# A change to a kernel

A Trainium2 kernel in Tile. Each change is traced through the code before it is run; then its result is given, and at the end why.

## The inputs

From the reference program:

~~~python
D_MODEL = 1024
BATCH = 1
SEQ = 1024
DEPTH = 1
CHUNK = 64
Q_BLOCK = 128
SB_HEADS = 16
SB_HEAD_DIM = D_MODEL // SB_HEADS
SB_WIDTH = SB_HEADS * SB_HEAD_DIM
CONV_WIDTH = D_MODEL
CONV_K = 3
N_BRANCH = 2
FFN_HIDDEN = -(-8 * D_MODEL // (3 * 256)) * 256
IN_WIDTH = 3 * SB_WIDTH + 3 * CONV_WIDTH + N_BRANCH * D_MODEL
EPS = 1e-6
kernel_name = "stickbreak_shortconv_griffin_adaln_block"
_drawn_inputs = setup_inputs
def setup_inputs(seed: int = 0) -> dict:
    key = jax.random.key(seed)
    ks = jax.random.split(key, 18)
    f32 = jnp.float32
    def nrm(k, shape, fan_in):
        return jax.random.normal(k, shape, f32) * (fan_in ** -0.5)
    def gain(k, shape):
        return 1.0 + 0.02 * jax.random.normal(k, shape, f32)
    return {
        "x": jax.random.normal(ks[0], (BATCH, SEQ, D_MODEL), f32),
        "c": jax.random.normal(ks[1], (BATCH, D_MODEL), f32),
        "ada_w": nrm(ks[2], (DEPTH, D_MODEL, 6 * D_MODEL), D_MODEL),
        "ada_b": 0.02 * jax.random.normal(ks[3], (DEPTH, 6 * D_MODEL), f32),
        "ln1_g": gain(ks[4], (DEPTH, D_MODEL)),
        "w_in": nrm(ks[5], (DEPTH, D_MODEL, IN_WIDTH), D_MODEL),
        "q_norm_g": gain(ks[6], (DEPTH, SB_HEAD_DIM)),
        "k_norm_g": gain(ks[7], (DEPTH, SB_HEAD_DIM)),
        "conv_w": nrm(ks[8], (DEPTH, CONV_K, CONV_WIDTH), CONV_K),
        "w_branch_a": nrm(ks[9], (DEPTH, SB_WIDTH, D_MODEL), SB_WIDTH),
        "w_branch_b": nrm(ks[10], (DEPTH, CONV_WIDTH, D_MODEL), CONV_WIDTH),
        "w_out": nrm(ks[11], (DEPTH, D_MODEL, D_MODEL), D_MODEL),
        "ln2_g": gain(ks[12], (DEPTH, D_MODEL)),
        "w_ffn_gate": nrm(ks[13], (DEPTH, D_MODEL, FFN_HIDDEN), D_MODEL),
        "w_ffn_up": nrm(ks[14], (DEPTH, D_MODEL, FFN_HIDDEN), D_MODEL),
        "w_ffn_down": nrm(ks[15], (DEPTH, FFN_HIDDEN, D_MODEL), FFN_HIDDEN),
    }
def setup_inputs(seed=0):
    import zlib
    import numpy as np
    out = dict(_drawn_inputs(seed))
    spreads = {}
    factors = {'ln1_g': 2.738, 'q_norm_g': 8.0, 'k_norm_g': 8.0, 'ln2_g': 5.273}
    for name, (base, spread) in spreads.items():
        noise = np.random.default_rng([zlib.crc32(name.encode()), seed]).standard_normal(out[name].shape)
        drawn = base * np.exp(spread * noise) if base else spread * noise
        out[name] = __import__('jax').numpy.asarray(drawn.astype(out[name].dtype))
    for name, factor in factors.items():
        out[name] = (out[name] * factor).astype(out[name].dtype)
    return out
~~~

## The kernel

This version passes the check below. Parts that the changes do not touch are left out, as marked.

~~~python
from contextlib import ExitStack
import numpy as np
import concourse.bass as bass
import concourse.tile as tile
from concourse import mybir
from concourse.masks import make_identity
F32 = mybir.dt.float32
F32R = mybir.dt.float32r
AF = mybir.ActivationFunctionType
ALU = mybir.AluOpType
AX = mybir.AxisListType
PSUM = bass.MemoryType.PSUM
DRAM = bass.MemoryType.DRAM
P = 128
T = 1024
D = 1024
KT = D // P
H = 16
DH = 64
HID = 2816
NWARM = 8
SECS = (2, 4, 3, 5)
NH = HID // P
EPS = 1e-6
def block_kernel(tc, x, x_t, cols, ada_1, ada_2, ada_row, w_qkv, w_cg, w_a, w_b, w_o, w_g, w_u, w_d, out):
    nc = tc.nc
    st = ExitStack()
    const = st.enter_context(tc.tile_pool(name="const", bufs=1, reuse_waits="tile"))
    bigp = st.enter_context(tc.tile_pool(name="bigp", bufs=1, reuse_waits="tile"))
    drp = st.enter_context(tc.tile_pool(name="drp", bufs=1, space=DRAM))
    uid = [0]
    def nm(s):
        uid[0] += 1
        return f"{s}_{uid[0]}"
    def big():
        return bigp.tile([P, KT, 512], F32R, tag="big", bufs=4, name=nm("big"))
    wps = [None, 0, 0]
    def open_w(name, nraw, n):
        es = ExitStack()
        wps[:] = [es.enter_context(tc.tile_pool(name=name, bufs=1, reuse_waits="tile")), nraw, n]
        return es
    def load_w(src):
        wp, nraw, bufs = wps
        raw = wp.tile([P, 1024], F32, tag="raw", bufs=nraw, name=nm("raw"))
        nc.sync.dma_start(raw, src)
        hi = wp.tile([P, 1024], F32R, tag="whi", bufs=bufs, name=nm("whi"))
        lo = wp.tile([P, 1024], F32R, tag="wlo", bufs=bufs, name=nm("wlo"))
        nc.scalar.activation(hi, raw, AF.Copy)
        nc.vector.tensor_tensor(out=lo, in0=raw, in1=hi.bitcast(F32), op=ALU.subtract)
        return hi, lo
    d_q = [drp.tile([KT, P, T], F32, name=f"d_q{e}") for e in range(2)]
    d_k = [drp.tile([KT, P, T], F32, name=f"d_k{e}") for e in range(2)]
    d_v = drp.tile([H, P, KT, P], F32, name="d_v")
    d_yb = [[drp.tile([P, KT, 512], F32, name=f"d_yb{e}{n}") for n in range(2)] for e in range(2)]
    d_ya = [[drp.tile([P, KT, 512], F32, name=f"d_ya{e}{n}") for n in range(2)] for e in range(2)]
    d_sga = drp.tile([KT, P, T], F32, name="d_sga")
    d_sgb = drp.tile([KT, P, T], F32, name="d_sgb")
    d_mb = drp.tile([KT, P, T], F32, name="d_mb")
    d_g = [drp.tile([P, D], F32, name=f"d_g{e}") for e in range(2)]
    d_x1 = drp.tile([KT, P, D], F32, name="d_x1")
    dm = const.tile([P, D], F32, name="dm")
    nc.gpsimd.memset(dm, 0.0)
    ident = dm[:, D - P:]
    make_identity(nc, ident)
    ones = const.tile([P, P], F32, name="ones")
    nc.vector.memset(ones, 1.0)
    nhalf = const.tile([P, 8], F32, name="nhalf")
    nc.vector.memset(nhalf, -0.5)
    cst = const.tile([P, 82], F32, name="cst")
# ... lines 70 to 73 left out
    qgc, kgc = cst[:, 80:81], cst[:, 81:82]
    nc.vector.tensor_scalar(out=qgc, in0=qgc, scalar1=0.125, scalar2=None, op0=ALU.mult)
    mod = const.tile([P, 4, 8], F32, name="mod")
    rqs = ExitStack()
    rqp = rqs.enter_context(tc.tile_pool(name="rqp", bufs=1, side="right", reuse_waits="tile"))
    rq = rqp.tile([P, 2, 8, H], F32, name="rq")
    def rstd_of(ss, scale, pool, w, r=None, eng=nc.gpsimd):
        m = pool.tile([P, 8], F32, tag="rs_m", bufs=3, name=nm("rs_m"))
        if r is None:
            r = pool.tile([P, 8], F32, tag="rs_r", bufs=3, name=nm("rs_r"))[:, :w]
        eng.tensor_scalar(out=m[:, :w], in0=ss, scalar1=scale, scalar2=EPS, op0=ALU.mult, op1=ALU.add)
        nc.gpsimd.tensor_tensor(out=r, in0=m[:, :w], in1=nhalf[:, :w], op=ALU.pow)
        return r
    psA = ExitStack()
    pps = psA.enter_context(tc.tile_pool(name="psA", bufs=1, space=PSUM, reuse_waits="tile"))
    def ps_pj():
        return pps.tile([P, 512], F32, tag="pj", bufs=5, name=nm("pj"))
    def ps_tr():
        return pps.tile([P, 512], F32, tag="tr", bufs=2, name=nm("tr"))
    def ps_md():
        return pps.tile([P, 512], F32, tag="md", bufs=1, name=nm("md"))
    sw = open_w("wpa", 3, 6)
    def in_order(i0):
        prev = {}
        for i in nc.cur_bb.bb.instructions[i0:]:
            if i.engine in prev:
                tc.add_manual_dep(i, prev[i.engine].name,
                                  mybir.DependencyInfo(mybir.DependencyClass.NoSync, mybir.DependencyReason.DATA),
                                  reason="in_order")
            prev[i.engine] = i
    i0 = len(nc.cur_bb.bb.instructions)
    s1 = ExitStack()
    sp = s1.enter_context(tc.tile_pool(name="start", bufs=1, reuse_waits="tile"))
    csig = const.tile([P, 8], F32, name="csig")
    nc.scalar.activation(csig, ct, AF.Sigmoid)
    ca = const.tile([P, 8], F32, name="ca")
    nc.vector.tensor_tensor(out=ca, in0=ct, in1=csig, op=ALU.mult)
    xt = sp.tile([P, KT, T], F32, name="xt")
    sqb = bigp.tile([P, 4, T], F32, tag="big", bufs=4, name=nm("sqb"))
    adb = bigp.tile([P, 2, KT, 256], F32, tag="big", bufs=4, name=nm("adb"))
    for k in range(KT):
        nc.sync.dma_start(xt[:, k, :], x_t[k])
    wq = []
    MC0, MC, MS, NS1, NM = 3, 2, 4, 2, 2
    ads = []
    def load_ada(e):
        ad = adb[:, e] if e < 2 else sp.tile([P, KT, 256], F32, tag="ada", bufs=3, name=nm("ada"))
        nc.sync.dma_start(ad, ada_1[e])
        ads.append(ad)
    def load_wq(qt):
        wp, nraw, bufs = wps
        raw = wp.tile([P, 1024], F32, tag="raw", bufs=nraw, name=nm("raw"))
        nc.sync.dma_start(raw, w_qkv[0, qt])
        hi = wp.tile([P, 1024], F32R, tag="whi", bufs=bufs, name=nm("whi"))
        lo = wp.tile([P, 1024], F32R, tag="wlo", bufs=bufs, name=nm("wlo"))
        wraw.append(raw)
        wq.append((hi, lo))
    wraw = []
    def split_wq(k):
        cs = slice(k % 2 * 512, k % 2 * 512 + 512)
        hi, lo = wq[k // 2]
        nc.scalar.activation(hi[:, cs], wraw[k // 2][:, cs], AF.Copy)
        nc.gpsimd.tensor_tensor(out=lo[:, cs], in0=wraw[k // 2][:, cs], in1=hi[:, cs].bitcast(F32), op=ALU.subtract)
# ... lines 137 to 140 left out
    a1 = const.tile([P, 8], F32, name="a1")
    def mod_sums(e):
        ad = ads[e]
        acc = sp.tile([P, 256], F32, tag="acc", bufs=2, name=nm("acc"))
        accs[e] = acc
        nc.vector.tensor_scalar(out=acc, in0=ad[:, 0, :], scalar1=ca[:, 0:1], scalar2=None, op0=ALU.mult)
        yield
        for k in range(1, KT):
            nc.vector.scalar_tensor_tensor(out=acc, in0=ad[:, k, :], scalar=ca[:, k:k + 1], in1=acc,
                                           op0=ALU.mult, op1=ALU.add)
            yield
    accs = {}
    def mod_end(e):
        acc = accs.pop(e)
        ps = ps_md()
        for j in range(2):
            nc.tensor.matmul(ps[:, j:j + 1], acc[:, j * P:(j + 1) * P], ones[:, 0:1], start=True, stop=True)
        nc.vector.tensor_tensor(out=mod[:, 0:2, e], in0=ps[:, :2], in1=acol[:, 0:2, e], op=ALU.add)
        nc.vector.scalar_tensor_tensor(out=a1[:, e:e + 1], in0=mod[:, 1, e:e + 1], scalar=1.0,
                                       in1=ln1[:, e:e + 1], op0=ALU.add, op1=ALU.mult)
# ... lines 161 to 179 left out
    def bcast(n):
        for i in range(4):
            nc.tensor.matmul(rsp[n][:, i * P:(i + 1) * P], rts[n][:, i:i + 1].broadcast_to([P, P]), ident,
                             start=True, stop=True)
    rs = sp.tile([P, T], F32, name="rs")
    hh = [big() for n in range(2)]
    hl = [big() for n in range(2)]
    def mod_cols(m, acc, k0, kn):
        ps = ps_md()
        for j in range(kn):
            nc.tensor.matmul(ps[:, j:j + 1], acc[:, j * P:(j + 1) * P], ones[:, 0:1], start=True, stop=True)
        nc.vector.tensor_tensor(out=mod[:, m, k0:k0 + kn], in0=ps[:, :kn], in1=acol[:, m, k0:k0 + kn], op=ALU.add)
    def norm_x(k, n):
        src = xt[:, k, n * 512:(n + 1) * 512]
        nc.vector.tensor_tensor(out=src, in0=src, in1=rs[:, n * 512:(n + 1) * 512] if k else rsp[n], op=ALU.mult)
    def make_h(k, n):
        src = xt[:, k, n * 512:(n + 1) * 512]
        nc.scalar.activation(src, src, AF.Identity, scale=a1[:, k:k + 1], bias=mod[:, 0, k:k + 1])
        nc.scalar.activation(hh[n][:, k, :], src, AF.Copy)
        nc.gpsimd.tensor_tensor(out=hl[n][:, k, :], in0=src, in1=hh[n][:, k, :].bitcast(F32), op=ALU.subtract)
    def mm_tok(ps, i, w, k0, k1, parts=(0, 1, 2)):
        n, t0 = i // 4, (i % 4) * P
        for k in range(k0, k1):
            wh = w[k // 2][0][:, (k % 2) * 512:(k % 2) * 512 + 512]
            wl = w[k // 2][1][:, (k % 2) * 512:(k % 2) * 512 + 512]
            sh = hh[n][:, k, t0:t0 + P]
            sl = hl[n][:, k, t0:t0 + P]
            for q, (a, b) in enumerate(((sh, wh), (sh, wl), (sl, wh))):
                if q in parts:
                    nc.tensor.matmul(ps, a, b, start=(k == 0 and q == 0), stop=(k == KT - 1 and q == 2))
    NPRE = 7
    for _ in ms0:
        pass
    def sums(k):
        ms = mod_sums(k)
        for j in range(8):
            next(ms)
            if j in (3, 5):
                norm_x(k, j // 4)
            yield
# ... lines 220 to 229 left out
    for n in range(2):
        nc.scalar.activation(rs[:, n * 512:(n + 1) * 512], rsp[n], AF.Copy)
    make_h(0, 1)
    NPRE = 7
    pss = [ps_pj() for i in range(5)] + [ps_tr() for i in range(2)]
    def real(k, i0, i1):
        for parts in ((0,), (1,), (2,)):
            for i in range(i0, i1):
                mm_tok(pss[i], i, wq, k, k + 1, parts)
    for _ in ms:
        pass
    for k in range(KT - 1):
        if k + 2 < KT:
            ms = sums(k + 2)
            for j in range(MS):
                next(ms)
        mc = MC if k else MC0
        real(k, 0, mc)
        split_wq(k + 1)
# ... lines 249 to 252 left out
        for _ in ms:
            pass
        if k + 4 < KT:
            load_ada(k + 4)
            if k % 2 == 0:
                load_wq(k // 2 + 2)
    in_order(i0)
    s1.close()
    s2 = ExitStack()
    ap = s2.enter_context(tc.tile_pool(name="pha", bufs=1, reuse_waits="tile"))
    def mods_later():
        for sec in SECS:
            acc = ap.tile([P, D], F32, tag="macc", bufs=2, name=nm("macc"))
            for k in range(8):
                ad = ap.tile([P, D], F32, tag="mada", bufs=2, name=nm("mada"))
                nc.scalar.dma_start(ad, ada_2[SECS.index(sec), k])
                if k == 0:
                    nc.vector.tensor_scalar(out=acc, in0=ad, scalar1=ca[:, k:k + 1], scalar2=None, op0=ALU.mult)
                else:
                    nc.vector.scalar_tensor_tensor(out=acc, in0=ad, scalar=ca[:, k:k + 1], in1=acc,
                                                   op0=ALU.mult, op1=ALU.add)
                yield
            yield
            yield
            if sec in (3, 4):
                mod_cols(sec - 1, acc, 0, 8)
            else:
                e = 0 if sec == 2 else 1
                gb_ = ap.tile([P, D], F32, tag="mgb", bufs=1, name=nm("mgb"))
                nc.scalar.dma_start(gb_, ada_row[e:e + 1, :].broadcast_to([P, D]))
                for n in range(2):
                    ps = ps_md()
                    nc.tensor.matmul(ps, ones, acc[:, n * 512:(n + 1) * 512], start=True, stop=True)
                    nc.vector.tensor_tensor(out=gb_[:, n * 512:(n + 1) * 512], in0=ps,
                                            in1=gb_[:, n * 512:(n + 1) * 512], op=ALU.add)
                nc.scalar.dma_start(d_g[e], gb_)
            yield
    ml = mods_later()
    def finish_qk(ps, i, ch, is_k):
        sq = ap.tile([P, 512], F32, tag="qsq", bufs=2, name=nm("qsq"))
        nc.scalar.activation(sq, ps, AF.Square)
        ss = ap.tile([P, 8], F32, tag="qss", bufs=3, name=nm("qss"))
        nc.vector.tensor_reduce(out=ss, in_=sq.rearrange("p (h d) -> p h d", d=DH), op=ALU.add, axis=AX.X)
        qn = ap.tile([P, 512], F32, tag="qn", bufs=3, name=nm("qn"))
        if is_k:
            r = rstd_of(ss, 1.0 / DH, ap, 8)
            nc.vector.tensor_tensor(out=qn.rearrange("p (h d) -> p h d", d=DH),
                                    in0=ps.rearrange("p (h d) -> p h d", d=DH),
                                    in1=r.unsqueeze(2).broadcast_to([P, 8, DH]), op=ALU.mult)
        else:
            nc.scalar.activation(qn, ps, AF.Copy)
            rstd_of(ss, 1.0 / DH, ap, 8, rq[:, 0, i, 8 * ch:8 * ch + 8])
            nc.gpsimd.tensor_scalar(out=rq[:, 1, i, 8 * ch:8 * ch + 8], in0=rq[:, 0, i, 8 * ch:8 * ch + 8],
                                    scalar1=-1.0, scalar2=None, op0=ALU.mult)
        yield
        tr = ps_tr()
        for j in range(4):
            nc.tensor.transpose(tr[:, j * P:(j + 1) * P], qn[:, j * P:(j + 1) * P], ident)
        g = kgc if is_k else qgc
        dst = d_k if is_k else d_q
        hi = ap.tile([P, 512], F32R, tag="qhi", bufs=3, name=nm("qhi"))
        lo = ap.tile([P, 512], F32R, tag="qlo", bufs=3, name=nm("qlo"))
        nc.scalar.activation(hi, tr, AF.Identity, scale=g)
        nc.vector.scalar_tensor_tensor(out=lo, in0=tr, scalar=g, in1=hi.bitcast(F32), op0=ALU.mult, op1=ALU.subtract)
        for e, t in ((0, hi), (1, lo)):
            nc.scalar.dma_start(dst[e][4 * ch:4 * ch + 4, :, i * P:(i + 1) * P].rearrange("j p t -> p j t"),
                                t.rearrange("p (j t) -> p j t", j=4).bitcast(F32))
    def finish_v(ps, i, ch):
        vs = ap.tile([P, 8, P], F32R, tag="vs", bufs=2, name=nm("vs"))
        pv = ps.rearrange("p (h d) -> p h d", d=DH)
        nc.scalar.activation(vs[:, :, :DH], pv, AF.Copy)
        nc.vector.tensor_tensor(out=vs[:, :, DH:], in0=pv, in1=vs[:, :, :DH].bitcast(F32), op=ALU.subtract)
        nc.scalar.dma_start(d_v[8 * ch:8 * ch + 8, :, i, :].rearrange("h p d -> p h d"), vs.bitcast(F32))
    tails = []
    for cc in range(6):
        kind, ch = cc // 2, cc % 2
        w = wq if cc == 0 else [load_w(w_qkv[cc, j]) for j in range(4)]
        for i in ((5, 6, 0, 1, 2, 3, 4, 7) if cc == 0 else range(8)):
            if cc == 0 and i < NPRE:
                ps = pss[i]
                mm_tok(ps, i, w, 7, 8)
            else:
                ps = ps_pj()
                mm_tok(ps, i, w, 0, 8)
            while len(tails) >= 2:
                next(tails.pop(0), None)
            if kind < 2:
                tails.append(finish_qk(ps, i, ch, kind == 1))
                next(tails[-1])
            else:
                finish_v(ps, i, ch)
            if cc > 0:
                next(ml, None)
    for tl in tails:
        next(tl, None)
    for _ in ml:
        pass
    s2.close()
    sw.close()
    psA.close()
    psB = ExitStack()
    pps = psB.enter_context(tc.tile_pool(name="psB", bufs=1, space=PSUM, reuse_waits="tile"))
    sw = open_w("wpb", 2, 3)
    fpool = ExitStack()
    fp = fpool.enter_context(tc.tile_pool(name="phf", bufs=1, reuse_waits="tile"))
    fqpool = ExitStack()
    fq = fqpool.enter_context(tc.tile_pool(name="phg", bufs=1, reuse_waits="tile"))
    s3 = ExitStack()
    bp = s3.enter_context(tc.tile_pool(name="phb", bufs=1, reuse_waits="tile"))
    NPT = 3
    pts = [bp.tile([P, D + 1], F32, name=f"pt{j}") for j in range(NPT)]
    for pt in pts:
        nc.gpsimd.memset(pt[:, D:D + 1], 0.0)
    def att_load(h):
        pr, e0 = h // 2, (h % 2) * DH
        if e0 == 0:
            skl = bp.tile([P, T], F32R, tag="skl", bufs=1, name=nm("skl"))
            nc.sync.dma_start(skl.bitcast(F32), d_k[1][pr])
            hd["skl"] = skl
        sqt = bp.tile([P, T], F32R, tag="sq", bufs=2, name=nm("sqt"))
        skh = bp.tile([P, T], F32R, tag="skh", bufs=2, name=nm("skh"))
        vt = bp.tile([P, KT, P], F32R, tag="vt", bufs=2, name=nm("vt"))
        for e in range(2):
            r0 = e * DH if e0 == 0 else DH - e * DH
            nc.sync.dma_start(sqt[r0:r0 + DH].bitcast(F32), d_q[e][pr, e0:e0 + DH, :])
            nc.sync.dma_start(skh[e * DH:(e + 1) * DH].bitcast(F32), d_k[0][pr, e0:e0 + DH, :])
        nc.sync.dma_start(vt.bitcast(F32), d_v[h])
        hd[h] = (sqt, skh, hd["skl"], vt)
    hd = {}
    ats = {}
    sgs = {}
    def att_scores(h, i):
        e0 = (h % 2) * DH
        sqt, skh, skl, _ = hd[h]
        n = (i + 1) * P
        off = D - n
        pt = pts[(h * 8 + i) % NPT]
        sg = bp.tile([P, D], F32, tag="sg", bufs=NSG, name=nm("sg"))
        sgs[h, i] = sg
        for s0 in range(0, n, 512):
            m = min(512, n - s0)
            z = pps.tile([P, 512], F32, tag="z", bufs=NZ, name=nm("z"))
            nc.tensor.matmul(z[:, :m], sqt[:, i * P:(i + 1) * P], skh[:, s0:s0 + m], start=True, stop=False)
            nc.tensor.matmul(z[:, :m], sqt[e0:e0 + DH, i * P:(i + 1) * P], skl[e0:e0 + DH, s0:s0 + m], start=False, stop=True)
            nc.scalar.activation(pt[:, off + s0:off + s0 + m], z[:, :m], AF.Sigmoid, scale=rq[:, 1, i, h:h + 1])
            nc.scalar.activation(sg[:, s0:s0 + m], z[:, :m], AF.Sigmoid, scale=rq[:, 0, i, h:h + 1])
            if s0 + m < n:
                yield m / 512 * 0.43
        rev = slice(D - 1, off - 1 if off else None, -1)
        nc.vector.tensor_tensor_scan(out=pt[:, rev], data0=pt[:, rev], data1=dm[:, rev], initial=0.0,
# ... lines 403 to 405 left out
    def att_trans(h, i):
        sg = sgs.pop((h, i))
        for b0 in range(0, i + 1, 4):
            nb = min(4, i + 1 - b0)
            key = (h, i // 2, b0 // 4)
            if key not in ats:
                ats[key] = (bp.tile([P, 4, 256], F32R, tag="ath", bufs=3, name=nm("ath")),
                            bp.tile([P, 4, 256], F32R, tag="atl", bufs=3, name=nm("atl")))
            th, tl = ats[key]
            tr = pps.tile([P, 512], F32, tag="tr", bufs=NTR, name=nm("tr"))
# ... lines 416 to 423 left out
    def att_av(h, g):
        pr, e0 = h // 2, (h % 2) * DH
        vt = hd[h][3]
        o = pps.tile([P, 256], F32, tag="o", bufs=1, name=nm("o"))
# ... lines 428 to 432 left out
        tmp = bp.tile([DH, 256], F32, tag="otmp", bufs=1, name=nm("otmp"))
        yv = bp.tile([DH, 256], F32, tag="oy", bufs=2, name=nm("oy"))
        yh = bp.tile([DH, 256], F32R, tag="oyh", bufs=1, name=nm("oyh"))
        yl = bp.tile([DH, 256], F32R, tag="oyl", bufs=1, name=nm("oyl"))
# ... lines 437 to 444 left out
    NZ, NTR, NPJ, DAV, KQ = 3, 2, 2, 2, 2
    NSG = 2
# ... lines 447 to 461 left out
    def ps_f():
        return pps.tile([P, 512], F32, tag="pj", bufs=NPJ, name=nm("pj"))
    def mm_ch(ps, w, ah, al, k0=0, k1=KT):
        wh = w[0].rearrange("p (k m) -> p k m", k=KT)
        wl = w[1].rearrange("p (k m) -> p k m", k=KT)
        for k in range(k0, k1):
            nc.tensor.matmul(ps, wh[:, k, :], ah[:, k, :], start=(k == 0), stop=False)
            nc.tensor.matmul(ps, wh[:, k, :], al[:, k, :], start=False, stop=False)
            nc.tensor.matmul(ps, wl[:, k, :], ah[:, k, :], start=False, stop=(k == KT - 1))
    def fillers():
        for m in range(KT):
            u = fq.tile([P, T + 2], F32, tag="u", bufs=1, name=nm("u"))
# ... lines 474 to 476 left out
            for n in range(2):
                ps = ps_f()
                for kk in range(0, KT, KQ):
                    if kk:
                        yield 0.65 * KQ
                    mm_ch(ps, w, hh[n], hl[n], kk, kk + KQ)
                cs_ = fq.tile([P, 512], F32, tag="cc", bufs=2, name=nm("cc"))
                nc.scalar.activation(cs_, ps, AF.Copy)
                cs.append(cs_)
                yield 0.65 * KQ
            w = load_w(w_cg[2, m])
            for n in range(2):
                ps = ps_f()
                for kk in range(0, KT, KQ):
                    if kk:
                        yield 0.65 * KQ
                    mm_ch(ps, w, hh[n], hl[n], kk, kk + KQ)
                nc.vector.tensor_tensor(out=u[:, 2 + n * 512:514 + n * 512], in0=ps, in1=cs[n], op=ALU.mult)
                yield 0.65 * KQ
            w = load_w(w_cg[0, m])
            for n in range(2):
                y = fp.tile([P, 512], F32, tag="st", bufs=3, name=nm("cy"))
                s = n * 512
                nc.gpsimd.tensor_scalar(out=y, in0=u[:, s + 2:s + 514], scalar1=cw[:, m, 2:3], scalar2=None, op0=ALU.mult)
                nc.vector.scalar_tensor_tensor(out=y, in0=u[:, s + 1:s + 513], scalar=cw[:, m, 1:2], in1=y, op0=ALU.mult, op1=ALU.add)
                nc.vector.scalar_tensor_tensor(out=y, in0=u[:, s:s + 512], scalar=cw[:, m, 0:1], in1=y, op0=ALU.mult, op1=ALU.add)
                ps = ps_f()
                for kk in range(0, KT, KQ):
                    if kk:
                        yield 0.65 * KQ
                    mm_ch(ps, w, hh[n], hl[n], kk, kk + KQ)
                yb = y
                nc.vector.tensor_tensor(out=yb, in0=ps, in1=y, op=ALU.mult)
                yh = fq.tile([P, 512], F32R, tag="ybh", bufs=2, name=nm("ybh"))
                yl = fq.tile([P, 512], F32R, tag="ybl", bufs=2, name=nm("ybl"))
                nc.scalar.activation(yh, yb, AF.Copy)
                nc.gpsimd.tensor_tensor(out=yl, in0=yb, in1=yh.bitcast(F32), op=ALU.subtract)
                nc.scalar.dma_start(d_yb[0][n][:, m, :], yh.bitcast(F32))
                nc.scalar.dma_start(d_yb[1][n][:, m, :], yl.bitcast(F32))
                yield 0.65 * KQ
        for sec, dst in ((4, d_sgb), (3, d_sga)):
            for m in range(KT):
                w = load_w(w_cg[sec, m])
                for n in range(2):
                    ps = ps_f()
                    for kk in range(0, KT, KQ):
                        if kk:
                            yield 0.65 * KQ
                        mm_ch(ps, w, hh[n], hl[n], kk, kk + KQ)
                    s = fp.tile([P, 512], F32, tag="st", bufs=3, name=nm("sgo"))
                    nc.scalar.activation(s, ps, AF.Sigmoid)
                    nc.scalar.dma_start(dst[m, :, n * 512:(n + 1) * 512], s)
                    yield 0.65 * KQ
        yh, yl = [], []
        for n in range(2):
            yh.append(big())
            nc.sync.dma_start(yh[n].bitcast(F32), d_yb[0][n])
            yl.append(big())
            nc.sync.dma_start(yl[n].bitcast(F32), d_yb[1][n])
        for m in range(KT):
            w = load_w(w_b[m])
            for n in range(2):
                sb = fp.tile([P, 512], F32, tag="sgi", bufs=2, name=nm("sgi"))
                nc.sync.dma_start(sb, d_sgb[m, :, n * 512:(n + 1) * 512])
                ps = ps_f()
                for kk in range(0, KT, KQ):
                    if kk:
                        yield 0.65 * KQ
                    mm_ch(ps, w, yh[n], yl[n], kk, kk + KQ)
                mb = fp.tile([P, 512], F32, tag="st", bufs=3, name=nm("mb"))
                nc.vector.tensor_tensor(out=mb, in0=ps, in1=sb, op=ALU.mult)
                nc.scalar.dma_start(d_mb[m, :, n * 512:(n + 1) * 512], mb)
                yield 0.65 * KQ
    FILL = 6 * 16 * 5.2
    ATT = sum((i + 1) * 0.2175 + (i % 2) * (i + 1) * 0.22 for i in range(8)) * H
    fl = fillers()
    ta = tf = 0.0
    ratio = (FILL - 40.0) / ATT
    for ca_ in attention():
        ta += ca_
        while tf < ta * ratio:
            d_ = next(fl, None)
            if d_ is None:
                tf = 1e9
                break
            tf += d_
    for _ in fl:
        pass
    s3.close()
    rqs.close()
    fqpool.close()
    swx = ExitStack()
    wx = swx.enter_context(tc.tile_pool(name="wpx", bufs=1, side="right", reuse_waits="tile"))
    w_pre = []
    def preload_wo():
        for j in range(2):
            raw = wx.tile([P, 1024], F32, tag="raw", bufs=1, name=nm("raw"))
            cn = 1024 - 512 * j
            nc.sync.dma_start(raw[:, :cn], w_o[0, j, :, :cn])
            for k in range(2 - j):
                hi = wx.tile([P, 512], F32R, tag="whi", bufs=3, name=nm("whi"))
                lo = wx.tile([P, 512], F32R, tag="wlo", bufs=3, name=nm("wlo"))
                nc.scalar.activation(hi, raw[:, k * 512:(k + 1) * 512], AF.Copy)
                nc.vector.tensor_tensor(out=lo, in0=raw[:, k * 512:(k + 1) * 512], in1=hi.bitcast(F32), op=ALU.subtract)
                w_pre.append((hi, lo))
    s4 = ExitStack()
    cp = s4.enter_context(tc.tile_pool(name="phc", bufs=1, reuse_waits="tile"))
    yah = [cp.tile([P, KT, 512], F32R, name=f"yah{n}") for n in range(2)]
    yal = [cp.tile([P, KT, 512], F32R, name=f"yal{n}") for n in range(2)]
    for n in range(2):
        for k in range(KT):
            nc.sync.dma_start(yah[n][:, k, :].bitcast(F32), d_ya[0][n][:, k, :])
            nc.sync.dma_start(yal[n][:, k, :].bitcast(F32), d_ya[1][n][:, k, :])
    mh, mlo = [None] * 2, [None] * 2
    for m in range(KT):
# ... lines 592 to 594 left out
        for n in range(2):
            sa = fp.tile([P, 512], F32, tag="sgi", bufs=2, name=nm("sgi"))
            nc.sync.dma_start(sa, d_sga[m, :, n * 512:(n + 1) * 512])
            mb = fp.tile([P, 512], F32, tag="st", bufs=3, name=nm("mb"))
# ... lines 599 to 613 left out
    pps = psD.enter_context(tc.tile_pool(name="psD", bufs=1, space=PSUM, reuse_waits="tile"))
    sw = ExitStack()
    wp = sw.enter_context(tc.tile_pool(name="wpd", bufs=1, reuse_waits="tile"))
    s6 = ExitStack()
    dp = s6.enter_context(tc.tile_pool(name="phd", bufs=1, reuse_waits="tile"))
    def bank():
        return pps.tile([P, 512], F32, tag="e", bufs=8, name=nm("e"))
    def load_raw(src):
        raw = wp.tile([P, 1024], F32, tag="raw", bufs=3, name=nm("raw"))
        nc.sync.dma_start(raw, src)
        return raw
    def split(src):
        hi = wp.tile([P, 512], F32R, tag="whi", bufs=9, name=nm("whi"))
        lo = wp.tile([P, 512], F32R, tag="wlo", bufs=9, name=nm("wlo"))
        nc.scalar.activation(hi, src, AF.Copy)
        nc.vector.tensor_tensor(out=lo, in0=src, in1=hi.bitcast(F32), op=ALU.subtract)
        return hi, lo
    g1b = dp.tile([P, D], F32, name="g1b")
    nc.scalar.dma_start(g1b, d_g[0])
    a2 = const.tile([P, 8], F32, name="a2")
    nc.vector.scalar_tensor_tensor(out=a2, in0=mod[:, 3, :], scalar=1.0, in1=ln2, op0=ALU.add, op1=ALU.mult)
    def split_big(dh, dl, src):
        for k in range(0, 4, 2):
            nc.scalar.activation(dh[:, k:k + 2], src[:, k:k + 2], AF.Copy)
            nc.vector.tensor_tensor(out=dl[:, k:k + 2], in0=src[:, k:k + 2], in1=dh[:, k:k + 2].bitcast(F32),
                                    op=ALU.subtract)
# ... lines 640 to 657 left out
    tails = []
    for ch in range(2):
# ... lines 660 to 663 left out
        if ch == 1:
            swx.close()
            s5 = ExitStack()
            hp = s5.enter_context(tc.tile_pool(name="phh", bufs=1, side="right", reuse_waits="tile"))
            h2t = {q: hp.tile([P, 4, 512], F32, name=f"h2b{q}") for q in ("01", "11", "t2", "00", "10")}
# ... lines 669 to 671 left out
        for i in range(8):
            n, t0 = i // 4, (i % 4) * P
            xi = dp.tile([P, 512], F32, tag="xr", bufs=3, name=nm("xr"))
            nc.scalar.dma_start(xi, x[i * P:(i + 1) * P, cs])
            ps = bank()
            for k in range(KT):
                nc.tensor.matmul(ps, mh[n][:, k, t0:t0 + P], w[k][0], start=(k == 0), stop=False)
                nc.tensor.matmul(ps, mh[n][:, k, t0:t0 + P], w[k][1], start=False, stop=False)
                nc.tensor.matmul(ps, mlo[n][:, k, t0:t0 + P], w[k][0], start=False, stop=(k == KT - 1))
            tm = dp.tile([P, 512], F32, tag="tm", bufs=2, name=nm("tm"))
            nc.vector.tensor_tensor(out=tm, in0=ps, in1=g1b[:, cs], op=ALU.mult)
# ... lines 683 to 686 left out
            x1 = dp.tile([P, D], F32, tag="x1", bufs=2, name=nm("x1"))
# ... lines 688 to 690 left out
            ss = dp.tile([P, 1], F32, tag="ss", bufs=3, name=nm("ss"))
            xn = dp.tile([P, D], F32, tag="xn", bufs=2, name=nm("xn"))
            nc.scalar.activation(xn, x1, AF.Square, accum_out=ss)
            r = rstd_of(ss, 1.0 / D, dp, 1)
            nc.vector.tensor_scalar(out=xn, in0=x1, scalar1=r[:, 0:1], scalar2=None, op0=ALU.mult)
            if tails:
                norm2_tail(*tails.pop())
            tails.append((i, xn))
            if i == 5:
                bh, bl = big(), big()
                for e in range(2):
                    split_big(bh[:, 4 * e:4 * e + 4], bl[:, 4 * e:4 * e + 4], h2b[e][0])
    rh = [bh[:, 0:4], bh[:, 4:8], None, None, None, None, None]
    rl = [bl[:, 0:4], bl[:, 4:8], None, None, None, None, None]
    NJ = NH // 2
    def prod(ps, w, q):
        wh = w[0].rearrange("p (k m) -> p k m", k=4)
        wl = w[1].rearrange("p (k m) -> p k m", k=4)
        for k in range(4):
            nc.tensor.matmul(ps, wh[:, k, :], rh[q][:, k, :], start=(k == 0), stop=False)
            nc.tensor.matmul(ps, wh[:, k, :], rl[q][:, k, :], start=False, stop=False)
            nc.tensor.matmul(ps, wl[:, k, :], rh[q][:, k, :], start=False, stop=(k == 3))
    pre = {}
    for key, src in (((0, 0), w_g), ((0, 1), w_u), ((1, 0), w_g)):
        raw = load_raw(src[key[0]])
        ps = bank()
        prod(ps, split(raw[:, :512]), 0)
        p2 = bank()
        prod(p2, split(raw[:, 512:]), 1)
        if tails:
            norm2_tail(*tails.pop())
        pre[key] = (ps, p2)
    def wsum(j, e, src, eng):
        raw = load_raw(src[j])
        a11, a12 = raw[:, :512], raw[:, 512:]
        if (j, e) in pre:
            p1, p2 = pre[j, e]
        else:
            p1, p2 = bank(), bank()
            prod(p1, split(a11), 0)
            prod(p2, split(a12), 1)
        raw2 = load_raw(src[j + NJ])
        a21, a22 = raw2[:, :512], raw2[:, 512:]
        if (j, e) == (0, 0):
            s1, s2, s3, s4 = a21, wp.tile([P, 512], F32, name="s2"), a11, a12
        else:
            s1, s2, s3, s4 = (cp.tile([P, 512], F32, tag=f"ws{q}", bufs=1, name=nm("ws")) for q in range(4))
        tt(eng, s3, a11, a21, ALU.subtract)
        tt(eng, s2, a22, s3, ALU.subtract)
        tt(eng, s1, a21, a22, ALU.add)
        tt(eng, s4, a12, s2, ALU.subtract)
        return p1, p2, s1, s2, s3, s4, a22
    def tt(eng, out, a, b, op):
        eng.tensor_tensor(out=out, in0=a, in1=b, op=op)
    first = wsum(0, 0, w_g, nc.vector)
    s6.close()
    s6 = ExitStack()
    ep = s6.enter_context(tc.tile_pool(name="phe", bufs=1, reuse_waits="tile"))
    th, tl = big(), big()
    rh[4], rh[5], rl[4], rl[5] = th[:, 4:8], th[:, 0:4], tl[:, 4:8], tl[:, 0:4]
    for q in (6, 2, 3):
        rh[q] = ep.tile([P, 4, 512], F32R, name=f"rh{q}")
        rl[q] = ep.tile([P, 4, 512], F32R, name=f"rl{q}")
    split_big(rh[5], rl[5], t2f)
    split_big(rh[4], rl[4], h2b[0][1])
    nc.gpsimd.tensor_tensor(out=h2b[0][0], in0=t2f, in1=h2b[0][0], op=ALU.subtract)
    split_big(rh[2], rl[2], h2b[1][1])
    split_big(rh[6], rl[6], h2b[0][0])
    nc.vector.tensor_tensor(out=h2b[1][0], in0=h2b[1][0], in1=t2f, op=ALU.subtract)
    split_big(rh[3], rl[3], h2b[1][0])
    s5.close()
    s7 = ExitStack()
    cp = s7.enter_context(tc.tile_pool(name="phc2", bufs=1, side="right", reuse_waits="tile"))
    def ct(tag, bufs):
        return cp.tile([P, 512], F32, tag=tag, bufs=bufs, name=nm(tag))
    def strassen(j, e, src):
        p1, p2, s1, s2, s3, s4, a22 = first if (j, e) == (0, 0) else wsum(j, e, src, nc.gpsimd)
        c11, c21, c12, c22 = (ct(f"c{q}{e}", 1) for q in range(4))
        nc.scalar.activation(c11, p1, AF.Copy)
        p6 = bank()
        prod(p6, split(s2), 5)
        tt(nc.vector, c21, p6, c11, ALU.add)
        tt(nc.vector, c11, p2, c11, ALU.add)
        p5 = bank()
        prod(p5, split(s1), 4)
        tt(nc.vector, c12, p5, c21, ALU.add)
        p7 = bank()
        prod(p7, split(s3), 6)
        tt(nc.vector, c22, p7, c12, ALU.add)
        tt(nc.vector, c21, p7, c21, ALU.add)
        p3 = bank()
        prod(p3, split(s4), 2)
        tt(nc.vector, c12, p3, c12, ALU.add)
        p4 = bank()
# ... lines 785 to 787 left out
    d_f = {(q, j): drp.tile([P, 1024], F32, name=f"d_f{q}_{j}") for q in range(7) for j in range(NJ)}
    def put_f(q, j, src):
        fs = cp.tile([P, 2, 512], F32R, tag="fs", bufs=3, name=nm("fs"))
        nc.scalar.activation(fs[:, 0], src, AF.Copy)
        tt(nc.vector, fs[:, 1], src, fs[:, 0].bitcast(F32), ALU.subtract)
        (nc.gpsimd if j == NJ - 1 else nc.scalar).dma_start(d_f[q, j], fs.rearrange("p a t -> p (a t)").bitcast(F32))
# ... lines 794 to 817 left out
    e2 = s8.enter_context(tc.tile_pool(name="phe2", bufs=1, reuse_waits="tile"))
    wd = [bigp.tile([P, 4, 1024], F32, tag="big", bufs=4, name=nm("wd")) for n in range(4)]
    wd = [w_[:, n, :] for w_ in wd for n in range(4)] + [e2.tile([P, 1024], F32, name=nm("wdx")) for n in range(2 * NJ - 16)]
    def get_f(q, j):
        f = e2.tile([P, 2, 512], F32R, tag="f", bufs=6, name=nm("f"))
        last_f[0] = nc.sync.dma_start(f.rearrange("p a t -> p (a t)").bitcast(F32), d_f[q, j])
        return f
    last_f = [None]
    ftiles = {}
    def load_wd(ht, ch):
        cs = slice(ch * 512, ch * 512 + 512)
        nc.sync.dma_start(wd[ht][:, cs], w_d[ht * P:(ht + 1) * P, cs])
# ... lines 830 to 833 left out
    g2b = e2.tile([P, D], F32, name="g2b")
    u2t = [e2.tile([P, 512], F32, name=f"u2t{t}") for t in range(4)]
    vt = [e2.tile([P, 512], F32, name=f"vt{t}") for t in range(4)]
    def down(ps, q, rhs, last=False):
        def mm(t, j, f, w):
            sh, sl = f[:, 0, t * P:(t + 1) * P], f[:, 1, t * P:(t + 1) * P]
            nc.tensor.matmul(ps[t], sh, w[0], start=(j == 0), stop=False)
            nc.tensor.matmul(ps[t], sh, w[1], start=False, stop=False)
            nc.tensor.matmul(ps[t], sl, w[0], start=False, stop=(j == NJ - 1))
        held = []
# ... lines 844 to 857 left out
    def finish(src, add, n, t, ch):
        cs = slice(ch * 512, ch * 512 + 512)
        i = 4 * n + t
        xo = e2.tile([P, 512], F32, tag="xo", bufs=2, name=nm("xo"))
        nc.sync.dma_start(xo, d_x1[i, :, cs])
        o = e2.tile([P, 512], F32, tag="o", bufs=2, name=nm("o"))
        tt(nc.vector, o, src, add, ALU.add)
        tt(nc.vector, o, o, g2b[:, cs], ALU.mult)
        tt(nc.gpsimd, o, o, xo, ALU.add)
        nc.sync.dma_start(out[i * P:(i + 1) * P, cs], o)
# ... lines 868 to 878 left out
    def r_t2(j):
        t2 = e2.tile([P, 512], F32, tag="t2", bufs=2, name=nm("t2"))
        tt(nc.gpsimd, R0[j][:, c1], R0[j][:, c1], R0[j][:, c0], ALU.subtract)
        tt(nc.gpsimd, t2, R1[j][:, c1], R0[j][:, c1], ALU.subtract)
        tt(nc.vector, R0[j][:, c0], t2, R0[j][:, c0], ALU.subtract)
        tt(nc.vector, R1[j][:, c0], R1[j][:, c0], t2, ALU.subtract)
        return t2
    p3 = [e2.tile([P, 512], F32, name=f"p3{t}") for t in range(4)]
# ... lines 887 to 905 left out
    for t in range(4):
        xo = e2.tile([P, 512], F32, tag="xo", bufs=2, name=nm("xo"))
# ... lines 908 to 919 left out
def kernel(x, c, ada_w, ada_b, ln1_g, w_in, q_norm_g, k_norm_g, conv_w,
           w_branch_a, w_branch_b, w_out, ln2_g, w_ffn_gate, w_ffn_up, w_ffn_down):
    import concourse.bacc as bacc
    from concourse.bass_utils import run_bass_kernel_spmd
    def cc(a):
        return np.ascontiguousarray(np.asarray(a))
    def tcols(w):
        return cc(np.asarray(w).reshape(KT, P, -1, P).transpose(2, 1, 0, 3).reshape(-1, P, KT * P))
    def rows(w):
        return cc(np.asarray(w).reshape(4, 2, P, -1, 512).transpose(3, 0, 2, 1, 4).reshape(-1, 4, P, 1024))
# ... lines 930 to 933 left out
    consts = np.concatenate([
# ... lines 935 to 937 left out
        np.tile(np.asarray(q_norm_g)[0], 2).reshape(P, 1), np.tile(np.asarray(k_norm_g)[0], 2).reshape(P, 1)], axis=1)
# ... lines 939 to 956 left out
    for n, a in arrays.items():
        aps[n] = nc.dram_tensor(n, a.shape, mybir.dt.from_np(a.dtype), kind="ExternalInput").ap()
    aps["out"] = nc.dram_tensor("out", (T, D), F32, kind="ExternalOutput").ap()
# ... lines 960 to 964 left out
~~~

## The check

Each version is built for the chip and then run in the instruction-level simulator with its race detector on. The run must end, and the outputs must be finite and agree with the reference within bounds. A version can fail by a data race, a semaphore race, a deadlock, NaN or inf, wrong values, a read of memory that it has not written, or a refusal by the build. The simulator fills memory that was never written with NaN and refuses most reads of bytes that still belong to an earlier tile. Tile gives a tile its slot at its first write; tiles of one tag take their slots in the order in which the code first writes them, while other ready work may be reordered; a deadlock over slots is found when the kernel is built.

## Change 1, to the kernel above

~~~diff
--- before.py
+++ after.py
@@ -58,6 +58,7 @@
     d_mb = drp.tile([KT, P, T], F32, name="d_mb")
     d_g = [drp.tile([P, D], F32, name=f"d_g{e}") for e in range(2)]
     d_x1 = drp.tile([KT, P, D], F32, name="d_x1")
+    d_t = {q: drp.tile([P, 2, 4, 512], F32, name=f"d_t{q}") for q in (5, 4, 6, 3)}
     dm = const.tile([P, D], F32, name="dm")
     nc.gpsimd.memset(dm, 0.0)
     ident = dm[:, D - P:]
@@ -84,6 +85,15 @@
         eng.tensor_scalar(out=m[:, :w], in0=ss, scalar1=scale, scalar2=EPS, op0=ALU.mult, op1=ALU.add)
         nc.gpsimd.tensor_tensor(out=r, in0=m[:, :w], in1=nhalf[:, :w], op=ALU.pow)
         return r
+    def half_prod(ps, w, fh, fl):
+        wh = w[0].rearrange("p (k m) -> p k m", k=4)
+        wl = w[1].rearrange("p (k m) -> p k m", k=4)
+        for k in range(4):
+            nc.tensor.matmul(ps, wh[:, k, :], fh[:, k, :], start=(k == 0), stop=False)
+            nc.tensor.matmul(ps, wh[:, k, :], fl[:, k, :], start=False, stop=False)
+            nc.tensor.matmul(ps, wl[:, k, :], fh[:, k, :], start=False, stop=(k == 3))
+    def tt(eng, out, a, b, op):
+        eng.tensor_tensor(out=out, in0=a, in1=b, op=op)
     psA = ExitStack()
     pps = psA.enter_context(tc.tile_pool(name="psA", bufs=1, space=PSUM, reuse_waits="tile"))
     def ps_pj():
@@ -260,11 +270,26 @@
     s1.close()
     s2 = ExitStack()
     ap = s2.enter_context(tc.tile_pool(name="pha", bufs=1, reuse_waits="tile"))
+    s2b = ExitStack()
+    mp = s2b.enter_context(tc.tile_pool(name="phm", bufs=1, side="right", reuse_waits="tile"))
+    def side_work(a, b):
+        while True:
+            done = 0
+            for g, n in ((a, 2), (b, 1)):
+                for j in range(n):
+                    try:
+                        next(g)
+                    except StopIteration:
+                        done += 1
+                        break
+                    yield
+            if done == 2:
+                return
     def mods_later():
         for sec in SECS:
-            acc = ap.tile([P, D], F32, tag="macc", bufs=2, name=nm("macc"))
+            acc = mp.tile([P, D], F32, tag="macc", bufs=2, name=nm("macc"))
             for k in range(8):
-                ad = ap.tile([P, D], F32, tag="mada", bufs=2, name=nm("mada"))
+                ad = mp.tile([P, D], F32, tag="mada", bufs=2, name=nm("mada"))
                 nc.scalar.dma_start(ad, ada_2[SECS.index(sec), k])
                 if k == 0:
                     nc.vector.tensor_scalar(out=acc, in0=ad, scalar1=ca[:, k:k + 1], scalar2=None, op0=ALU.mult)
@@ -278,7 +303,7 @@
                 mod_cols(sec - 1, acc, 0, 8)
             else:
                 e = 0 if sec == 2 else 1
-                gb_ = ap.tile([P, D], F32, tag="mgb", bufs=1, name=nm("mgb"))
+                gb_ = mp.tile([P, D], F32, tag="mgb", bufs=1, name=nm("mgb"))
                 nc.scalar.dma_start(gb_, ada_row[e:e + 1, :].broadcast_to([P, D]))
                 for n in range(2):
                     ps = ps_md()
@@ -287,7 +312,27 @@
                                             in1=gb_[:, n * 512:(n + 1) * 512], op=ALU.add)
                 nc.scalar.dma_start(d_g[e], gb_)
             yield
-    ml = mods_later()
+    def factors():
+        for j in range(4):
+            b = [[mp.tile([P, 512], F32, tag=f"tb{e}{n}", bufs=1, name=nm("tb")) for n in range(2)] for e in range(2)]
+            for e in range(2):
+                for n in range(2):
+                    tt(nc.gpsimd, b[e][n], hh[n][:, 4 * e + j, :].bitcast(F32), hl[n][:, 4 * e + j, :].bitcast(F32), ALU.add)
+                yield
+            tt(nc.gpsimd, b[0][1], b[0][1], b[0][0], ALU.subtract)
+            tt(nc.gpsimd, b[1][1], b[1][1], b[0][1], ALU.subtract)
+            yield
+            tt(nc.gpsimd, b[0][0], b[1][1], b[0][0], ALU.subtract)
+            tt(nc.gpsimd, b[1][0], b[1][0], b[1][1], ALU.subtract)
+            yield
+            for q, t in ((5, b[1][1]), (4, b[0][1]), (6, b[0][0]), (3, b[1][0])):
+                ts = mp.tile([P, 2, 512], F32R, tag="ts", bufs=2, name=nm("ts"))
+                nc.scalar.activation(ts[:, 0], t, AF.Copy)
+                tt(nc.vector, ts[:, 1], t, ts[:, 0].bitcast(F32), ALU.subtract)
+                nc.scalar.dma_start(d_t[q][:, :, j, :], ts.bitcast(F32))
+                if q in (4, 3):
+                    yield
+    ml = side_work(mods_later(), factors())
     def finish_qk(ps, i, ch, is_k):
         sq = ap.tile([P, 512], F32, tag="qsq", bufs=2, name=nm("qsq"))
         nc.scalar.activation(sq, ps, AF.Square)
@@ -323,7 +368,8 @@
         nc.scalar.activation(vs[:, :, :DH], pv, AF.Copy)
         nc.vector.tensor_tensor(out=vs[:, :, DH:], in0=pv, in1=vs[:, :, :DH].bitcast(F32), op=ALU.subtract)
         nc.scalar.dma_start(d_v[8 * ch:8 * ch + 8, :, i, :].rearrange("h p d -> p h d"), vs.bitcast(F32))
-    tails = []
+    GR, NG = 3, 3
+    tails, nml = [], 0
     for cc in range(6):
         kind, ch = cc // 2, cc % 2
         w = wq if cc == 0 else [load_w(w_qkv[cc, j]) for j in range(4)]
@@ -342,14 +388,87 @@
             else:
                 finish_v(ps, i, ch)
             if cc > 0:
-                next(ml, None)
+                while nml < 70 / 36 * ((cc - 1) * 8 + i + 1):
+                    nml += 1
+                    next(ml, None)
+            if (cc, i) == (5, 4):
+                for _ in ml:
+                    pass
+                s2b.close()
+                gws = ExitStack()
+                gw = gws.enter_context(tc.tile_pool(name="wpg", bufs=1, side="right", reuse_waits="tile"))
     for tl in tails:
         next(tl, None)
-    for _ in ml:
-        pass
     s2.close()
     sw.close()
     psA.close()
+    psG = ExitStack()
+    pps = psG.enter_context(tc.tile_pool(name="psG", bufs=1, space=PSUM, reuse_waits="tile"))
+    sg_ = ExitStack()
+    gp = sg_.enter_context(tc.tile_pool(name="phg1", bufs=1, reuse_waits="tile"))
+    def g_bank():
+        return pps.tile([P, 512], F32, tag="e", bufs=8, name=nm("e"))
+    def g_raw(src):
+        raw = gw.tile([P, 1024], F32, tag="raw", bufs=GR, name=nm("raw"))
+        nc.sync.dma_start(raw, src)
+        return raw
+    def g_split(src):
+        hi = gw.tile([P, 512], F32R, tag="whi", bufs=8, name=nm("whi"))
+        lo = gw.tile([P, 512], F32R, tag="wlo", bufs=8, name=nm("wlo"))
+        nc.scalar.activation(hi, src, AF.Copy)
+        tt(nc.vector, lo, src, hi.bitcast(F32), ALU.subtract)
+        return hi, lo
+    ft = {q: gp.tile([P, 2, 4, 512], F32R, name=f"ft{q}") for q in (5, 4, 6, 3)}
+    fac = {0: (hh[0][:, 0:4], hl[0][:, 0:4]), 1: (hh[0][:, 4:8], hl[0][:, 4:8]), 2: (hh[1][:, 4:8], hl[1][:, 4:8])}
+    for q, t in ft.items():
+        fac[q] = (t[:, 0], t[:, 1])
+    def g_prod(w, q):
+        ps = g_bank()
+        half_prod(ps, w, *fac[q])
+        return ps
+    gates = [(sec, dst, j) for sec, dst in ((4, d_sgb), (3, d_sga)) for j in range(4)]
+    pre = {}
+    def first_two(g):
+        sec, _, j = gates[g]
+        raw = g_raw(w_cg[sec, j])
+        return g_prod(g_split(raw[:, :512]), 0), g_prod(g_split(raw[:, 512:]), 1), raw
+    for g in range(NG):
+        pre[g] = first_two(g)[:2]
+    for q, t in ft.items():
+        nc.sync.dma_start(t.bitcast(F32), d_t[q])
+    for g, (sec, dst, j) in enumerate(gates):
+        p1, p2, raw = (*pre[g], g_raw(w_cg[sec, j])) if g in pre else first_two(g)
+        raw2 = g_raw(w_cg[sec, j + 4])
+        a11, a12, a21, a22 = raw[:, :512], raw[:, 512:], raw2[:, :512], raw2[:, 512:]
+        s1, s2_, s3, s4 = (gp.tile([P, 512], F32, tag=f"ws{q}", bufs=1, name=nm("ws")) for q in range(4))
+        tt(nc.gpsimd, s3, a11, a21, ALU.subtract)
+        tt(nc.gpsimd, s2_, a22, s3, ALU.subtract)
+        tt(nc.gpsimd, s1, a21, a22, ALU.add)
+        tt(nc.gpsimd, s4, a12, s2_, ALU.subtract)
+        c11, c21, c12, c22 = (gp.tile([P, 512], F32, tag=f"c{q}", bufs=2, name=nm("c")) for q in range(4))
+        def put(c, m, n):
+            nc.scalar.activation(c, c, AF.Sigmoid)
+            nc.scalar.dma_start(dst[m, :, n * 512:(n + 1) * 512], c)
+        nc.scalar.activation(c11, p1, AF.Copy)
+        p6 = g_prod(g_split(s2_), 5)
+        tt(nc.vector, c21, p6, c11, ALU.add)
+        tt(nc.vector, c11, p2, c11, ALU.add)
+        put(c11, j, 0)
+        p5 = g_prod(g_split(s1), 4)
+        tt(nc.vector, c12, p5, c21, ALU.add)
+        p7 = g_prod(g_split(s3), 6)
+        tt(nc.vector, c22, p7, c12, ALU.add)
+        put(c22, j + 4, 1)
+        tt(nc.vector, c21, p7, c21, ALU.add)
+        p3 = g_prod(g_split(s4), 2)
+        tt(nc.vector, c12, p3, c12, ALU.add)
+        put(c12, j, 1)
+        p4 = g_prod(g_split(a22), 3)
+        tt(nc.vector, c21, p4, c21, ALU.add)
+        put(c21, j + 4, 0)
+    sg_.close()
+    gws.close()
+    psG.close()
     psB = ExitStack()
     pps = psB.enter_context(tc.tile_pool(name="psB", bufs=1, space=PSUM, reuse_waits="tile"))
     sw = open_w("wpb", 2, 3)
@@ -359,7 +478,7 @@
     fq = fqpool.enter_context(tc.tile_pool(name="phg", bufs=1, reuse_waits="tile"))
     s3 = ExitStack()
     bp = s3.enter_context(tc.tile_pool(name="phb", bufs=1, reuse_waits="tile"))
-    NPT = 3
+    NPT = 2
     pts = [bp.tile([P, D + 1], F32, name=f"pt{j}") for j in range(NPT)]
     for pt in pts:
         nc.gpsimd.memset(pt[:, D:D + 1], 0.0)
@@ -514,19 +633,6 @@
                 nc.scalar.dma_start(d_yb[0][n][:, m, :], yh.bitcast(F32))
                 nc.scalar.dma_start(d_yb[1][n][:, m, :], yl.bitcast(F32))
                 yield 0.65 * KQ
-        for sec, dst in ((4, d_sgb), (3, d_sga)):
-            for m in range(KT):
-                w = load_w(w_cg[sec, m])
-                for n in range(2):
-                    ps = ps_f()
-                    for kk in range(0, KT, KQ):
-                        if kk:
-                            yield 0.65 * KQ
-                        mm_ch(ps, w, hh[n], hl[n], kk, kk + KQ)
-                    s = fp.tile([P, 512], F32, tag="st", bufs=3, name=nm("sgo"))
-                    nc.scalar.activation(s, ps, AF.Sigmoid)
-                    nc.scalar.dma_start(dst[m, :, n * 512:(n + 1) * 512], s)
-                    yield 0.65 * KQ
         yh, yl = [], []
         for n in range(2):
             yh.append(big())
@@ -547,7 +653,7 @@
                 nc.vector.tensor_tensor(out=mb, in0=ps, in1=sb, op=ALU.mult)
                 nc.scalar.dma_start(d_mb[m, :, n * 512:(n + 1) * 512], mb)
                 yield 0.65 * KQ
-    FILL = 6 * 16 * 5.2
+    FILL = 4 * 16 * 5.2
     ATT = sum((i + 1) * 0.2175 + (i % 2) * (i + 1) * 0.22 for i in range(8)) * H
     fl = fillers()
     ta = tf = 0.0
@@ -704,12 +810,7 @@
     rl = [bl[:, 0:4], bl[:, 4:8], None, None, None, None, None]
     NJ = NH // 2
     def prod(ps, w, q):
-        wh = w[0].rearrange("p (k m) -> p k m", k=4)
-        wl = w[1].rearrange("p (k m) -> p k m", k=4)
-        for k in range(4):
-            nc.tensor.matmul(ps, wh[:, k, :], rh[q][:, k, :], start=(k == 0), stop=False)
-            nc.tensor.matmul(ps, wh[:, k, :], rl[q][:, k, :], start=False, stop=False)
-            nc.tensor.matmul(ps, wl[:, k, :], rh[q][:, k, :], start=False, stop=(k == 3))
+        half_prod(ps, w, rh[q], rl[q])
     pre = {}
     for key, src in (((0, 0), w_g), ((0, 1), w_u), ((1, 0), w_g)):
         raw = load_raw(src[key[0]])
@@ -740,8 +841,6 @@
         tt(eng, s1, a21, a22, ALU.add)
         tt(eng, s4, a12, s2, ALU.subtract)
         return p1, p2, s1, s2, s3, s4, a22
-    def tt(eng, out, a, b, op):
-        eng.tensor_tensor(out=out, in0=a, in1=b, op=op)
     first = wsum(0, 0, w_g, nc.vector)
     s6.close()
     s6 = ExitStack()
~~~

### Trace

1. The hunks in order.
   - DRAM `d_t` for q in 5, 4, 6, 3.
   - `half_prod` is added and `tt` moved up.
   - Right-side pool `mp` now holds macc, mada and mgb, plus the new `tb..` and `ts` tags.
   - `side_work` and `factors` are added.
   - Pacing becomes 70/36; `ml` is drained at (5, 4), where `s2b` closes and pool `gw` opens on the right.
   - A new gate phase uses PSUM pool `psG` (8 banks) and SBUF pool `phg1`.
   - `NPT` goes from 3 to 2.
   - The gate loop leaves `fillers`, and `FILL` shrinks.
   - `prod` calls `half_prod`; the late `tt` is removed.

2. Names. `tt` and `half_prod` are defined before `factors`, `g_split` and `wsum` call them. The gate loop rebinds `s1`, `s3` and `s4`. `s1.close()` has already run, and `s3 = ExitStack()` and `s4 = ExitStack()` come later. `pre` is reset by the later `pre = {}`. `put` reads `dst` in the trip that defines it. `ps_md` reads the rebound `pps`, but `ml` is drained at (5, 4) and the tails finish before `psA.close()`, so psG never serves a `md` tile.

3. The generator. `mods_later` yields 8+2+1 = 11 per section, 44 in all; `factors` yields 2+1+1+2 = 6 per j, 24 in all. `side_work` yields 68 times. At cc=1, i=0 the bound is 1.94, giving two steps; at (5, 4) it is 70/36·37 = 71.9, giving 72. An exhausted side raises StopIteration, which is counted; when both are spent it returns. The explicit drain precedes `s2b.close()`, and later `next(ml, None)` calls do nothing. No mp tile is touched after its pool closes.

4. Algebra of `factors`. b[e][n] = hi+lo is block B(e+1, n+1), with e the contraction half and n the token half.
   - b01 = B12−B11 = T1.
   - b11 = B22−T1 = T2.
   - b00 = T2−B11 = B22−B12 = T3.
   - b10 = B21−T2 = −T4.

   These are stored as q 5=T2, 4=T1, 6=T3, 3=−T4. `fac` 0, 1 and 2 are B11, B21 and B22. The weight side is s3 = A11−A21, s2_ = A22−s3, s1 = A21+A22, s4 = A12−s2_.

5. Combination, by hand for j=0.
   - c11 = P1; c21 = P6+P1; c11 = P2+P1 = C11, to (0, 0).
   - c12 = P5+P6+P1; c22 = P7+c12 = C22, to (4, 1).
   - c21 += P7; c12 += P3 = C12, to (0, 1); c21 += P4 (=A22·(−T4)) = C21, to (4, 0).

   These are the Winograd sums, signs included. c21 reads P1 before c11 is overwritten, and the in-place Sigmoid in `put` follows each last use. Blocks j and j+4 match `raw` = w_cg[sec, j] and `raw2` = w_cg[sec, j+4]; columns :512 are k 0–3, as `mm_ch` lays them out. For g=7 (sec 3, j=3) the rows are 3 and 7, so every row of `d_sgb` and `d_sga` is written. The values hold, with rounding only a little larger.

6. Shapes and engines. `d_t[q][:, :, j, :]` is [P, 2, 512], as is `ts`; j=0..3 fills all of `ft`'s [P, 2, 4, 512]. GpSimd operands are all SBUF: hh, hl, tb, raw and ws. The Trainium skill's PSUM page bars GpSimd from PSUM, and none of these lies there. Vector adds take one PSUM input and one SBUF input, within the same page's limit of one. Matmul operands are F32R and write 512 columns, one bank. Factors reach F32R through an activation and a Vector write, then DRAM through bitcasts.

7. Could `ft` be loaded before `d_t` is written? The writes go out on the scalar queue and the reads on sync, and queue order would not be enough. `d_t` is a pool tile, so Tile records the write-then-read dependency and generates the semaphores. All sixteen writes are traced before the loads. hh and hl are complete by then, since cc=0 multiplies all eight k for both halves. Closed.

8. Slots. Is there a cycle in psG? The three pre trips hold 6 of 8 banks. Trip 0: p6 is the 7th, p5 the 8th. p7 needs a release: p1 goes free after the c11 copy, and p2 and p6 go after their adds. p3 and p4 follow likewise, as slots come from a free pool. None of these releases depends on a later trip. At g=3 all pre banks have gone.

   `raw`, 3 slots: the three pre raws release once split, then each trip takes two; raw2 of trip g+1 waits only for readers in trip g. `whi`/`wlo`, 8 each: six pre splits, then s2_, s1; s3's split waits on the first pre product, which needs only hh and hl. The `ws` tags have one slot; the next trip's s3 waits for this trip's split. All waits point backwards.

9. Space, in bytes per partition, with `gw` open beside `pha`.
   - const 5248, big 65536, wpa 15·4096 = 61440.
   - pha: 4096+6144·3+8192+288 = 31008.
   - rq 1024; gw 12288+32768 = 45056.

   The sum is 209312. The limit is about 208 KiB, leaving about 3,500, which is under 5 KiB. The attention phase of the version before gives a firmer bound: 5248+65536+1024, wpb 32768, phf 10240, phg 16416, and phb 66560 plus three pts at 4128 = 12384, in all 210176 from printed tags alone. That build fits, and 209312 is below it. The mp phase is less: mp holds 20+8+8 = 36 KiB against gw's 44. The gate phase is 71808+45056+phg1 90112 = 206976. It fits.

   Pool order also holds. On the right, mp closes, gw opens and closes, and rq closes later; on the left, s2, then sw, then sg_.

10. `NPT = 2`. Does anything still need a third pt? The pts are fixed tiles, so reuse brings only tracked waits, and both get their zero column. `att_trans` takes `sgs`, not pt. Lines 403–405 and the attention order are partly left out. A pt is picked by the index h·8+i, and the `sg` of the same step already has `NSG = 2` slots. Nothing printed carries a pt beyond its own att_scores.

11. The removed gate loop. `d_sgb` is read in `fillers` and `d_sga` after it, both now written earlier. Tag "st" keeps its other users. `FILL` alters pacing only, and `for _ in fl` drains the rest.

12. Weighing. No fault turned up. The riskiest new access is the sync load of `ft` from `d_t`, closed by `d_t` being `drp.tile` with all its writers traced beforehand. Next comes the tight `gw` placement, bounded by the earlier attention phase. The residual doubt lies in the unseen attention lines with two pts. The forecast is that the version passes.

Verdict before the run: it passes the check (chance of passing: 85 in 100).

### Result

The version passed the check.

## Why change 1 passed

A near version deadlocked:

~~~text
DeadlockException: Deadlock detected!
Tile raw_503_2830 (needed by I-2831, InstDMACopy from kernel.py::413) is waiting for a slot of tag 'raw' of pool 'wpg' (bufs=2); all of that tag's slots are held by raw_489_2754, raw_496_2790.
If the tiles on a line above must be live at the same time, raise bufs= for their tag or give some of them another tag.
  line 1061, in kernel: with tile.TileContext(nc, schedule_with_timeline_sim=True) as tc:
~~~

From that version to this one:

~~~diff
--- before.py
+++ after.py
@@ -369,5 +369,5 @@
         nc.vector.tensor_tensor(out=vs[:, :, DH:], in0=pv, in1=vs[:, :, :DH].bitcast(F32), op=ALU.subtract)
         nc.scalar.dma_start(d_v[8 * ch:8 * ch + 8, :, i, :].rearrange("h p d -> p h d"), vs.bitcast(F32))
-    GR = 2
+    GR, NG = 3, 3
     tails, nml = [], 0
     for cc in range(6):
@@ -432,13 +432,11 @@
         sec, _, j = gates[g]
         raw = g_raw(w_cg[sec, j])
-        pre[g] = (g_prod(g_split(raw[:, :512]), 0), g_prod(g_split(raw[:, 512:]), 1), raw)
-    for g in range(GR):
-        first_two(g)
+        return g_prod(g_split(raw[:, :512]), 0), g_prod(g_split(raw[:, 512:]), 1), raw
+    for g in range(NG):
+        pre[g] = first_two(g)[:2]
     for q, t in ft.items():
         nc.sync.dma_start(t.bitcast(F32), d_t[q])
     for g, (sec, dst, j) in enumerate(gates):
-        if g not in pre:
-            first_two(g)
-        p1, p2, raw = pre.pop(g)
+        p1, p2, raw = (*pre[g], g_raw(w_cg[sec, j])) if g in pre else first_two(g)
         raw2 = g_raw(w_cg[sec, j + 4])
         a11, a12, a21, a22 = raw[:, :512], raw[:, 512:], raw2[:, :512], raw2[:, 512:]
~~~

The easiest place to break was the slots of tag `raw` in pool `wpg`. In the near version `GR = 2` served both as `bufs=GR` and as the count of pre trips. `first_two` stored the raw tile in `pre`, and `p1, p2, raw = pre.pop(g)` used it again inside the gate loop. Both slots were therefore held by the two preloaded raws until trip 0 had subtracted from the first one. Trip 0 needs `raw2 = g_raw(w_cg[sec, j + 4])` before those subtractions can run, so the raw2 load waited for a slot whose release waited on raw2's own trip. The message fits: the waiting tile is a DMA copy of tag 'raw' with bufs=2, and two earlier raws hold the slots. The names show that they are the two pre raws: one `first_two` call takes seven numbers from `nm` (one raw, and two each of whi, wlo and e), and 489, 496 and 503 are seven apart, so raw_503 is trip 0's raw2.

This version keeps only the products, `pre[g] = first_two(g)[:2]`, and loads the raw again with `(*pre[g], g_raw(w_cg[sec, j]))`. Each pre raw's last readers are then its own splits, so it frees before the loop. A trip holds at most two raws against three slots. The rule, that a slot frees only after its tile's last accessor, is how Tile releases a tile, and the message agrees with it.

On a chip. No chip run of this version is shown, and a pass in the simulator leaves that open.

The trace in hindsight. The forecast was right. Step 8 decided it: "the three pre raws release once split, then each trip takes two". That is the property the near version lacked, though the step did not name `[:2]` and the second `g_raw` as the lines that give it. Recounted: 44 + 24 = 68 yields, 70/36·37 = 71.9, 6 of 8 banks after three pre trips, the gw phase 209312, the earlier attention phase 210176, the gate phase 206976. 

The result settles the tight space of step 9 and the psG and whi/wlo slots of step 8. Step 10 rested partly on left-out attention lines, as it said; the pass settles `NPT = 2` for the check.

To carry over. When tiles are preloaded for several later trips from one tag, count the slots held until each tile's last reader against `bufs=`, including the next tile of that tag which the first trip needs before it can release any.
